# Deeper prefetch of the modulation-weight pieces, and folding their bias into the accumulation on the vector engine

A Trainium2 kernel in raw Bass, reviewed for correctness before it was run.

## The reference

~~~python
import jax, jax.numpy as jnp
from jax import lax
import numpy as np
D_MODEL = 1024
BATCH = 1
SEQ = 512
DEPTH = 1
GLA_HEADS = 4
GLA_DK = 64
GLA_DV = 128
GLA_LOWRANK = 16
GLA_GATE_NORM = 16.0
GLA_CHUNK = 64
SWA_HEADS = 8
SWA_KV_HEADS = 2
SWA_HD = 64
WINDOW = 128
ROPE_THETA = 500000.0
ROPE_DIMS = SWA_HD // 4
N_GROUPS = 4
EXPERTS_PER_GROUP = 8
TOP_K_IN_GROUP = 2
D_EXPERT = 256
EPS = 1e-6
GLA_WIDTH = GLA_HEADS * GLA_DV
SWA_WIDTH = SWA_HEADS * SWA_HD
MIX_WIDTH = GLA_WIDTH + SWA_WIDTH
IN_SIZES = (GLA_HEADS * GLA_DK,
            GLA_HEADS * GLA_DK,
            GLA_WIDTH,
            GLA_WIDTH,
            GLA_LOWRANK,
            SWA_WIDTH,
            SWA_KV_HEADS * SWA_HD,
            SWA_KV_HEADS * SWA_HD)
IN_WIDTH = sum(IN_SIZES)
kernel_name = "hymba_gla_swa_sink_hier_moe_adaln"
def rmsnorm(x, g):
    x32 = x.astype(jnp.float32)
    y = x32 * lax.rsqrt(jnp.mean(x32 * x32, axis=-1, keepdims=True) + EPS)
    return y.astype(x.dtype) * g
def rope_tables(positions):
    inv_freq = ROPE_THETA ** (-jnp.arange(0, ROPE_DIMS, 2, dtype=jnp.float32) / ROPE_DIMS)
    ang = positions.astype(jnp.float32)[..., None] * inv_freq
    return jnp.cos(ang)[:, :, None, :], jnp.sin(ang)[:, :, None, :]
def partial_rope(x, cos, sin):
    half = ROPE_DIMS // 2
    x32 = x.astype(jnp.float32)
    x1, x2, rest = x32[..., :half], x32[..., half:ROPE_DIMS], x32[..., ROPE_DIMS:]
    out = jnp.concatenate([x1 * cos - x2 * sin, x2 * cos + x1 * sin, rest], axis=-1)
    return out.astype(x.dtype)
def gla_mixer(q, k, v, g_out, a_low, w_a2, b_a2, gn_gain):
    B, S = q.shape[:2]
    nc, C, H, dk, dv = S // GLA_CHUNK, GLA_CHUNK, GLA_HEADS, GLA_DK, GLA_DV
    f32 = jnp.float32
    log_a = jax.nn.log_sigmoid((a_low @ w_a2 + b_a2).astype(f32)) / GLA_GATE_NORM
    log_a = log_a.reshape(B, nc, C, H, dk)
    qc = q.astype(f32).reshape(B, nc, C, H, dk) * (dk ** -0.5)
    kc = k.astype(f32).reshape(B, nc, C, H, dk)
    vc = v.astype(f32).reshape(B, nc, C, H, dv)
    b = jnp.cumsum(log_a, axis=2)
    b_last = b[:, :, -1:]
    q_dec = qc * jnp.exp(b)
    k_dec = kc * jnp.exp(-b)
    causal = jnp.tril(jnp.ones((C, C), dtype=bool))
    scores = jnp.einsum('bnthd,bnshd->bnhts', q_dec, k_dec)
    scores = jnp.where(causal, scores, 0.0)
    o_intra = jnp.einsum('bnhts,bnshe->bnthe', scores, vc)
    kv = jnp.einsum('bnshd,bnshe->bnhde', kc * jnp.exp(b_last - b), vc)
    decay = jnp.exp(b_last[:, :, 0])
    def step(state, inp):
        kv_n, dec_n = inp
        return dec_n[..., None] * state + kv_n, state
    s0 = jnp.zeros((B, H, dk, dv), f32)
    _, s_prev = lax.scan(step, s0, (jnp.moveaxis(kv, 1, 0), jnp.moveaxis(decay, 1, 0)))
    s_prev = jnp.moveaxis(s_prev, 0, 1)
    o_inter = jnp.einsum('bnthd,bnhde->bnthe', q_dec, s_prev)
    o = (o_intra + o_inter).reshape(B, S, H, dv)
    o = rmsnorm(o, gn_gain)
    o = o * jax.nn.silu(g_out.astype(f32).reshape(B, S, H, dv))
    return o.reshape(B, S, H * dv).astype(q.dtype)
def swa_sink_mixer(q, k, v, sinks, cos, sin):
    B, S = q.shape[:2]
    W, hd, Hkv = WINDOW, SWA_HD, SWA_KV_HEADS
    G = SWA_HEADS // Hkv
    nb = S // W
    q = partial_rope(q.reshape(B, S, SWA_HEADS, hd), cos, sin)
    k = partial_rope(k.reshape(B, S, Hkv, hd), cos, sin)
    qb = q.reshape(B, nb, W, Hkv, G, hd) * (hd ** -0.5)
    kb = k.reshape(B, nb, W, Hkv, hd)
    vb = v.reshape(B, nb, W, Hkv, hd)
    pad = ((0, 0), (1, 0), (0, 0), (0, 0), (0, 0))
    kk = jnp.concatenate([jnp.pad(kb, pad)[:, :-1], kb], axis=2)
    vv = jnp.concatenate([jnp.pad(vb, pad)[:, :-1], vb], axis=2)
    scores = jnp.einsum('bnqkgd,bnskd->bnkgqs', qb, kk).astype(jnp.float32)
    q_pos = jnp.arange(W)[:, None] + W
    k_pos = jnp.arange(2 * W)[None, :]
    rel = q_pos - k_pos
    band = (rel >= 0) & (rel < W)
    blk = jnp.arange(nb)[:, None, None]
    valid = band[None] & ((blk > 0) | (k_pos[None] >= W))
    scores = jnp.where(valid[None, :, None, None], scores, -jnp.inf)
    sink = jnp.broadcast_to(sinks.astype(jnp.float32).reshape(Hkv, G)[None, None, :, :, None, None],
                            scores.shape[:-1] + (1,))
    probs = jax.nn.softmax(jnp.concatenate([scores, sink], axis=-1), axis=-1)[..., :-1]
    out = jnp.einsum('bnkgqs,bnskd->bnqkgd', probs.astype(vv.dtype), vv)
    return out.reshape(B, S, SWA_HEADS * hd)
def hier_moe(h, w_grp, b_grp, w_exp, b_exp, w_gate, w_up, w_down):
    T = h.shape[0]
    grp_logits = (h @ w_grp + b_grp).astype(jnp.float32)
    grp_prob = jax.nn.softmax(grp_logits, axis=-1)
    grp_idx = jnp.argmax(grp_logits, axis=-1)
    grp_gate = jnp.take_along_axis(grp_prob, grp_idx[:, None], axis=1)[:, 0]
    exp_logits = (h @ w_exp + b_exp).astype(jnp.float32).reshape(T, N_GROUPS, EXPERTS_PER_GROUP)
    sel_logits = jnp.take_along_axis(exp_logits, grp_idx[:, None, None], axis=1)[:, 0]
    top_vals, top_idx = lax.top_k(sel_logits, TOP_K_IN_GROUP)
    top_w = jax.nn.softmax(top_vals, axis=-1) * grp_gate[:, None]
    within = jnp.sum(jax.nn.one_hot(top_idx, EXPERTS_PER_GROUP, dtype=jnp.float32) * top_w[..., None], axis=1)
    combine = (jax.nn.one_hot(grp_idx, N_GROUPS, dtype=jnp.float32)[:, :, None] * within[:, None, :]).astype(h.dtype)
    out = jnp.zeros_like(h)
    for gi in range(N_GROUPS):
        a = jnp.einsum('td,edf->tef', h, w_gate[gi])
        u = jnp.einsum('td,edf->tef', h, w_up[gi])
        act = jax.nn.silu(a) * u * combine[:, gi, :, None]
        out = out + jnp.einsum('tef,efd->td', act, w_down[gi])
    return out
def setup_inputs(seed: int = 0) -> dict:
    key = jax.random.key(seed)
    ks = jax.random.split(key, 24)
    D, L = D_MODEL, DEPTH
    nrm = lambda k, shape, s: jax.random.normal(k, shape, jnp.float32) * s
    return {
        "x": nrm(ks[0], (BATCH, SEQ, D), 1.0),
        "c": nrm(ks[1], (BATCH, D), 1.0),
        "positions": (jnp.arange(SEQ, dtype=jnp.int32)[None, :]
                      + jax.random.randint(ks[2], (BATCH, 1), 0, 1024, dtype=jnp.int32)),
        "ada_w": nrm(ks[3], (L, D, 6 * D), D ** -0.5),
        "ada_b": nrm(ks[4], (L, 6 * D), 0.02),
        "norm_mix_g": 1.0 + nrm(ks[5], (L, D), 0.02),
        "w_in": nrm(ks[6], (L, D, IN_WIDTH), D ** -0.5),
        "gla_w_a2": nrm(ks[7], (L, GLA_LOWRANK, GLA_HEADS * GLA_DK), GLA_LOWRANK ** -0.5),
        "gla_b_a2": nrm(ks[8], (L, GLA_HEADS * GLA_DK), 0.02),
        "gla_norm_g": 1.0 + nrm(ks[9], (L, GLA_HEADS, GLA_DV), 0.02),
        "swa_sinks": nrm(ks[10], (L, SWA_HEADS), 0.5),
        "w_out": nrm(ks[11], (L, MIX_WIDTH, D), MIX_WIDTH ** -0.5),
        "norm_ffn_g": 1.0 + nrm(ks[12], (L, D), 0.02),
        "w_grp": nrm(ks[13], (L, D, N_GROUPS), D ** -0.5),
        "b_grp": nrm(ks[14], (L, N_GROUPS), 0.01),
        "w_exp": nrm(ks[15], (L, D, N_GROUPS * EXPERTS_PER_GROUP), D ** -0.5),
        "b_exp": nrm(ks[16], (L, N_GROUPS * EXPERTS_PER_GROUP), 0.01),
        "w_gate": nrm(ks[17], (L, N_GROUPS, EXPERTS_PER_GROUP, D, D_EXPERT), D ** -0.5),
        "w_up": nrm(ks[18], (L, N_GROUPS, EXPERTS_PER_GROUP, D, D_EXPERT), D ** -0.5),
        "w_down": nrm(ks[19], (L, N_GROUPS, EXPERTS_PER_GROUP, D_EXPERT, D), D_EXPERT ** -0.5),
        "final_norm_g": 1.0 + nrm(ks[20], (D,), 0.02),
    }
def reference(x, c, positions, ada_w, ada_b, norm_mix_g, w_in, gla_w_a2, gla_b_a2, gla_norm_g,
              swa_sinks, w_out, norm_ffn_g, w_grp, b_grp, w_exp, b_exp, w_gate, w_up, w_down,
              final_norm_g):
    B, S, D = x.shape
    cos, sin = rope_tables(positions)
    c_act = jax.nn.silu(c)
    split_pts = [int(p) for p in np.cumsum(IN_SIZES)[:-1]]
    for l in range(DEPTH):
        mod = (c_act @ ada_w[l] + ada_b[l])[:, None, :]
        sh_a, sc_a, gt_a, sh_f, sc_f, gt_f = jnp.split(mod, 6, axis=-1)
        h = rmsnorm(x, norm_mix_g[l]) * (1.0 + sc_a) + sh_a
        proj = h @ w_in[l]
        g_q, g_k, g_v, g_g, g_a, s_q, s_k, s_v = jnp.split(proj, split_pts, axis=-1)
        o_gla = gla_mixer(g_q, g_k, g_v, g_g, g_a, gla_w_a2[l], gla_b_a2[l], gla_norm_g[l])
        o_swa = swa_sink_mixer(s_q, s_k, s_v, swa_sinks[l], cos, sin)
        mix = jnp.concatenate([o_gla, o_swa], axis=-1) @ w_out[l]
        x = x + gt_a * mix
        h = rmsnorm(x, norm_ffn_g[l]) * (1.0 + sc_f) + sh_f
        y = hier_moe(h.reshape(B * S, D), w_grp[l], b_grp[l], w_exp[l], b_exp[l],
                     w_gate[l], w_up[l], w_down[l]).reshape(B, S, D)
        x = x + gt_f * y
    return rmsnorm(x, final_norm_g)
_drawn_inputs = setup_inputs
def setup_inputs(seed=0):
    import zlib
    import numpy as np
    out = dict(_drawn_inputs(seed))
    spreads = {}
    factors = {'gla_b_a2': 5.789,
     'gla_norm_g': 7.24,
     'swa_sinks': 17.935,
     'b_grp': 20.055,
     'b_exp': 20.404,
     'final_norm_g': 9.08,
     'norm_ffn_g': 4.301}
    for name, (base, spread) in spreads.items():
        noise = np.random.default_rng([zlib.crc32(name.encode()), seed]).standard_normal(out[name].shape)
        drawn = base * np.exp(spread * noise) if base else spread * noise
        out[name] = __import__('jax').numpy.asarray(drawn.astype(out[name].dtype))
    for name, factor in factors.items():
        out[name] = (out[name] * factor).astype(out[name].dtype)
    return out
~~~

## The kernel before

This version passed the check below.

Parts that the change does not touch are left out, as marked.

~~~python
from contextlib import ExitStack
import numpy as np
import concourse.bass as bass
from concourse import mybir
P = 128
SEQ, D = 512, 1024
NB = SEQ // P
KD = D // P
GH, DK, DV, RANK = 4, 64, 128, 16
CHUNK = 64
SH, SKV, HD = 8, 2, 64
ROPE = HD // 4
HALF = ROPE // 2
THETA = 500000.0
NG, EPG = 4, 8
NE = NG * EPG
F = 256
FC = F // P
EPS = 1e-6
CQ, CK, CV, CG = 0, GH * DK, 2 * GH * DK, 2 * GH * DK + GH * DV
CA = CG + GH * DV
CSQ = CA + RANK
CSK = CSQ + SH * HD
CSV = CSK + SKV * HD
WIN = CSV + SKV * HD
CHUNKS = [(CA, CA + 512), (CA + 512, WIN), (CQ, CV), (CV, CG), (CG, CA)]
NCH = len(CHUNKS)
PARTS = [1, 0, 2, 4, 3, 5]
PC = 512
NPC = 2 * len(PARTS)
KH = KD // 2
TILE = 64
DEEP = SEQ // TILE - 1
ROWS = SEQ
XT = 2 * SEQ // TILE - 1
PAD = 8192
BIG = 1.0e30
SLOTS = 5
OUTS = 4
NT = NE + 1
NP = (NT + 1) // 2
F32, I32, U32 = mybir.dt.float32, mybir.dt.int32, mybir.dt.uint32
ALU = mybir.AluOpType
ACT = mybir.ActivationFunctionType
AX = mybir.AxisListType.X
def _projected(n, first, second, mods=()):
    last = n + 1 == NB
    return ([first, ("gla_decay", n), ("probs_turn", n), second, *mods, ("gla_operands", n)] +
            ([] if last else [("attn_turn", n + 1)]) + [("attn_value", n), ("gla_scores", n)] +
            ([("gate_scale", 0), ("mix_turn", 0)] if last else [("attn_score", n + 1)]) + [("gla_output", n)] +
            ([] if last else [("attn_exp", n + 1)]))
MIXER_ORDER = (
# ... lines 53 to 67 left out
     ("out_proj", 3, 0, 4), ("count", 1), ("places", 1), ("x_turn", 2), ("out_proj", 3, 0, 8), ("rows", 2), ("ids", 1),
     ("router", 2), ("out_proj", 3, 1, 8), ("norm2", 3), ("count", 2), ("x_turn", 3), ("places", 2), ("rows", 3),
     ("router", 3), ("ids", 2), ("count", 3), ("places", 3), ("ids", 3)]
)
FIRST = [0, 2, 1, 3] + list(range(4, NPC))
X_BANK = [4, 5, 6, 3, 4, 5, 6, 4]
SMALL = 16 * 9
CONSTS = 44
TURN = {s: n for n, s in enumerate(s for s in MIXER_ORDER if s[0] in ("proj", "mod"))}
def layer_kernel(nc, x, c, positions, ada_w, ada_b, norm_mix_g, w_in, gla_w_a2, gla_b_a2, gla_norm_g,
                 swa_sinks, w_out, norm_ffn_g, w_grp, b_grp, w_exp, b_exp, w_gate, w_up, w_down,
                 final_norm_g, out):
    h_rows = nc.dram_tensor("h_rows", [SEQ, D], F32, kind="Internal").ap()
    y_rows = nc.dram_tensor("y_rows", [2 * SEQ, D], F32, kind="Internal").ap()
    table = nc.dram_tensor("pair_table", [ROWS * NE, 1], I32, kind="Internal").ap()
    with ExitStack() as ctx:
        def sb(name, shape, dt=F32):
            return ctx.enter_context(nc.sbuf_tensor(name, shape, dt))
        def sem(name):
            return ctx.enter_context(nc.semaphore(name))
        CW = [hi - lo for lo, hi in CHUNKS]
        ring = sb("ring", [P, KD * WIN])
        at_c = {}
        off = 0
        for ch in (3, 4, 2, 0, 1):
            at_c[ch] = off
            off += KD * CW[ch]
        win_sb = [ring[:, at_c[ch]:at_c[ch] + KD * CW[ch]].rearrange("p (k n) -> p k n", k=KD)
                  for ch in range(NCH)]
        wide = sb("wide", [P, KD * D])
        ada_sb = [wide[:, i * KH * PC:(i + 1) * KH * PC].rearrange("p (k n) -> p k n", k=KH) for i in range(3)]
        o_ = 3 * KH * PC
        acc = wide[:, o_:o_ + 2 * PC].rearrange("p (a n) -> p a n", a=2)
        acc2 = wide[:, o_ + 2 * PC:o_ + 3 * PC]
        brow = wide[0:1, o_ + 3 * PC:o_ + 4 * PC]
        wout_sb = wide[:, :].rearrange("p (k n) -> p k n", k=KD)
        xres = sb("xres", [P, NB, D])
        hreg = sb("hreg", [P, KD * SEQ])
        hT = hreg[:, :].rearrange("p (k t) -> p k t", k=KD)
        proj = sb("proj", [P, NB, WIN])
        pflat = proj[:, :, :].rearrange("p b n -> p (b n)")
        scm = proj[:, :, 0:D]
        def shared(ch, start, size):
            return ring[:, at_c[ch] + start:at_c[ch] + start + size]
        probs = shared(0, 0, SH * 2 * P).rearrange("p (h s) -> p h s", h=SH)
        probsT = shared(0, SH * 2 * P, SH * 2 * P).rearrange("p (h c q) -> p h c q", h=SH, c=2)
        ropet = shared(0, 0, 4 * NB * 10 * HALF).rearrange("p (f b h d) -> p f b h d", f=4, b=NB, h=10)
        loga = shared(1, 0, NB * GH * DK).rearrange("p (b n) -> p b n", b=NB)
        lexp = shared(1, NB * GH * DK, NB * GH * DK).rearrange("p (b n) -> p b n", b=NB)
        gqT = shared(1, 1024, 512).rearrange("p (h t) -> p h t", h=GH)
        gqTm = shared(1, 1536, 512).rearrange("p (h t) -> p h t", h=GH)
        ebr = shared(2, 0, 512)
        enb = shared(2, 512, 256)
        krem = shared(2, 768, 256)
        qdup = shared(2, 1024, 512).rearrange("p (h c d) -> p h c d", h=GH, c=2)
        krm = shared(2, 1536, 512).rearrange("p (h c d) -> p h c d", h=GH, c=2)
        gkT = shared(2, 2048, 256).rearrange("p (h t) -> p h t", h=2)
        aT = shared(2, 2304, 512).rearrange("p (h t) -> p h t", h=GH)
        state = shared(2, 2816, 512).rearrange("p (h v) -> p h v", h=GH)
        kdec = shared(2, 3328, 256)
        osq = shared(2, 3584, 512)
        early = sb("early", [P, 2 * D])
        gt_a, mo_t = early[:, 0:D], early[:, D:2 * D]
        spare = sb("spare", [P, D])
        gt_f = sb("gt_f", [P, D])
        gla_g = sb("gla_g", [P, GH * DV])
        turned = sb("turned", [P, 4 * P + SKV * NB * P])
        sqT = turned[:, 0:4 * P].rearrange("p (h t) -> p h t", h=4)
        skT = turned[:, 4 * P:].rearrange("p (v b t) -> p v b t", v=SKV, b=NB)
        lowT = spare[0:32, 0:SEQ]
        wa2 = sb("wa2", [RANK + 1, GH * DK])
        fin_g = spare
        gt_fh = gt_f[:, 0:D // 2]
        ident = sb("ident", [P, P])
        causal = sb("causal", [P, P])
        u16 = sb("u16", [P, P])
        r16 = sb("r16", [P, P])
        ind16 = sb("ind16", [P, 2])
        blockm = sb("blockm", [P, P])
        band = sb("band", [P, 2 * P])
        ones = sb("ones", [P, P])
        ccol = sb("ccol", [P, KD])
        csil = sb("csil", [P, KD])
        mcol = sb("mcol", [P, 4, KD])
        ssq = sb("ssq", [P, 16])
        rstd = sb("rstd", [P, 16])
        halfm = sb("halfm", [P, 4])
        posi = sb("posi", [P, NB], I32)
        freq = sb("freq", [P, HALF])
        ang = sb("ang", [P, 3, NB * HALF])
        trig = sb("trig", [P, 2, NB * HALF])
        sinks = sb("sinks", [P, SH])
        sm = sb("sm", [P, 6, SH])
        dec = sb("dec", [P, 8])
        ps = [ctx.enter_context(nc.psum_tensor(f"ps{i}", [P, 512], F32)) for i in range(8)]
        consts, chain, c_in, x_in0 = (
            sem(n) for n in ('consts', 'chain', 'c_in', 'x_in0'))
        x_in1, x_in2, x_in3, pos_in = (
            sem(n) for n in ('x_in1', 'x_in2', 'x_in3', 'pos_in'))
        gain_in, small_in, ada_in0, ada_in1 = (
            sem(n) for n in ('gain_in', 'small_in', 'ada_in0', 'ada_in1'))
        ada_in2, brow_in, win_in0, win_in1 = (
            sem(n) for n in ('ada_in2', 'brow_in', 'win_in0', 'win_in1'))
        win_in2, win_in3, win_in4, wout_in = (
            sem(n) for n in ('win_in2', 'win_in3', 'win_in4', 'wout_in'))
        silu_e, ssq_ready, mean1_ready, rstd1_ready = (
            sem(n) for n in ('silu_e', 'ssq_ready', 'mean1_ready', 'rstd1_ready'))
        xs_ready, ada_rows, bias_added, acc_ready = (
            sem(n) for n in ('xs_ready', 'ada_rows', 'bias_added', 'acc_ready'))
        mod_col, col_vec, x_turned, h_dve = (
            sem(n) for n in ('mod_col', 'col_vec', 'x_turned', 'h_dve'))
        h_act = sem('h_act')
        turn_ready, turn_free, ang_ready, trig_ready = (
            sem(n) for n in ('turn_ready', 'turn_free', 'ang_ready', 'trig_ready'))
        rope_done, low_turned, low_ready, logit_ready = (
            sem(n) for n in ('rope_done', 'low_turned', 'low_ready', 'logit_ready'))
        logit_copied, negabs_ready, negabs_exp, ln_ready = (
            sem(n) for n in ('logit_copied', 'negabs_ready', 'negabs_exp', 'ln_ready'))
        loga_ready = sem('loga_ready')
        attn_turned, attn_copied, scores_ready, scores_masked = (
            sem(n) for n in ('attn_turned', 'attn_copied', 'scores_ready', 'scores_masked'))
        rowmax_ready, probs_ready, probs_scaled, probs_turned = (
            sem(n) for n in ('rowmax_ready', 'probs_ready', 'probs_scaled', 'probs_turned'))
        probs_copied, values_ready, attn_out = (
            sem(n) for n in ('probs_copied', 'values_ready', 'attn_out'))
        gla_logs, gla_exps, gla_ops, gla_turned = (
            sem(n) for n in ('gla_logs', 'gla_exps', 'gla_ops', 'gla_turned'))
        gla_q_copied, gla_k_copied, gla_scored, gla_masked = (
            sem(n) for n in ('gla_q_copied', 'gla_k_copied', 'gla_scored', 'gla_masked'))
        gla_kv, gla_state, gla_out, gla_squared = (
            sem(n) for n in ('gla_kv', 'gla_state', 'gla_out', 'gla_squared'))
        gla_mean, gla_rstd, gla_normed, gate_ready = (
            sem(n) for n in ('gla_mean', 'gla_rstd', 'gla_normed', 'gate_ready'))
        gate_scaled = sem('gate_scaled')
        mix_turned, mix_copied, out_proj_done, x1_done = (
            sem(n) for n in ('mix_turned', 'mix_copied', 'out_proj_done', 'x1_done'))
        squares2, mean2, rstd2, xn_ready = (
            sem(n) for n in ('squares2', 'mean2', 'rstd2', 'xn_ready'))
# ... lines 206 to 242 left out
        w_out_v = w_out.rearrange("l (k p) n -> p (l k) n", p=P)
        ada_v = ada_w.rearrange("l (p k) n -> p (l k) n", k=KD)
        x_v = x.rearrange("a (b p) d -> (a b) p d", p=P)
        out_v = out.rearrange("a (b p) d -> (a b) p d", p=P)
# ... lines 247 to 249 left out
        PART = KD * F
        part = [[ring[:, (3 * i + a) * PART:(3 * i + a + 1) * PART] for a in range(3)] for i in range(3)]
        part += [[wide[:, a * PART:(a + 1) * PART] for a in range(3)]]
        part += [[hreg[:, 0:PART], early[:, :], wide[:, 3 * PART:4 * PART]]]
        wg_sb = [t[0].rearrange("p (k f) -> p k f", k=KD) for t in part]
        wu_sb = [t[1].rearrange("p (k f) -> p k f", k=KD) for t in part]
# ... lines 256 to 269 left out
        NR = NG + NE
# ... lines 271 to 289 left out
        xtile_i = rt[:, 950:950 + 2 * XT].bitcast(I32).rearrange("p (a n) -> p a n", a=2)
        scat_ids = rt[:, 672:672 + NE].bitcast(I32)
        gath_ids = rt[:, 704:704 + NP].bitcast(I32)
        xids = rt[:, 724:728].bitcast(I32)
        xrun = rt[:, 736:736 + 4 * NE].rearrange("p (a n) -> p a n", a=4)
        xcol = rt[:, 864:864 + 4 * XT].rearrange("p (a n) -> p a n", a=4)
        EOFF = [0]
        def take(n):
            EOFF[0] += n
            return pflat[:, EOFF[0] - n:EOFF[0]]
        hg = [take(D) for i in range(2)]
        heT = [take(KD * P).rearrange("p (k t) -> p k t", k=KD) for i in range(2)]
        eo = [take(D // 2) for i in range(OUTS)]
        sg = [take(F)[TILE:P, :] for i in range(2)]
        eact = [take(F)[0:TILE, :] for i in range(2)]
        eactT = [take(FC * TILE).rearrange("p (c t) -> p c t", c=FC) for i in range(2)]
        xmask = take(XT * NE).rearrange("p (t n) -> p t n", t=XT)
        xdeep = take(DEEP * NE).rearrange("p (n m) -> p n m", n=NE)
        assert EOFF[0] <= NB * WIN
        padt = shared(1, 2048, ROWS * NE // P // 2).bitcast(I32)
        y_sb = [[ring[:, (2 * b + r) * D:(2 * b + r + 1) * D] for r in range(2)] for b in range(NB)]
        x_in = [x_in0, x_in1, x_in2, x_in3]
        y_in = [[y_in0, y_in1, y_in2, y_in3], x_in]
        block = ctx.enter_context(nc.Block())
        def bc(ap, shape):
            return ap.broadcast_to(shape)
        def score_place(h):
            return 3 + h % 2 + 2 * (h // 4), (h // 2 % 2) * 256
        def bank_of(stage):
            return stage[2] if stage[0:2] == ("proj", 0) else TURN[stage] % 2
        def logit_bank(b):
            return 3 if b else 7
        def place_bank(b):
            return 2 if b % 2 == 0 else 7
        def trig_b(i):
            return trig[:, i, :].rearrange("p (b d) -> p b d", b=NB).unsqueeze(2).broadcast_to([P, NB, 10, HALF])
        @block.sync
        def _(sp):
            sp.dma_start(ccol[:, :], c.rearrange("a (p k) -> (a p) k", k=KD)).then_inc(c_in, 16)
            ada_sem = [ada_in0, ada_in1, ada_in2]
            def piece(i):
                col = PARTS[i // 2] * D + (i % 2) * PC
                n = FIRST.index(i)
                for kh in range(2):
                    q = 2 * n + kh
                    if q >= 3:
                        sp.wait_ge(ada_rows, KH * (q - 2))
                    sp.dma_start(ada_sb[q % 3], ada_v[:, kh * KH:(kh + 1) * KH, col:col + PC])\
                        .then_inc(ada_sem[q % 3], 16)
                if n >= 1:
                    sp.wait_ge(bias_added, n)
                sp.dma_start(brow, ada_b[0:1, col:col + PC]).then_inc(brow_in, 16)
            def win(ch):
                lo, hi = CHUNKS[ch]
                sp.dma_start(win_sb[ch], w_in_v[:, :, lo:hi])\
                    .then_inc([win_in0, win_in1, win_in2, win_in3, win_in4][ch], 16)
            piece(0)
            for b in range(NB):
                sp.dma_start(xres[:, b, :], x_v[b]).then_inc(x_in[b], 16)
            piece(2)
            win(0)
            piece(1)
            piece(3)
            win(1)
            for i in range(4, 8):
                piece(i)
            win(2)
            piece(8)
            piece(9)
            win(3)
            piece(10)
            win(4)
            piece(11)
            sp.wait_ge(turn_ready, TURN[("mod", NPC - 1)] + 1)
            sp.dma_start(wout_sb[:, 0:4, :], w_out_v[:, 0:4, :]).then_inc(wout_in, 16)
            for kv in range(SKV):
                sp.dma_start(wout_sb[kv * HD:(kv + 1) * HD, 4:8, :],
                             w_out[0, GH * DV + kv * 4 * HD:GH * DV + (kv + 1) * 4 * HD, :]
                             .rearrange("(j d) n -> d j n", d=HD)).then_inc(wout_in, 16)
            def gates(e, u):
                sp.dma_start(part[u][0], gate_v[e]).then_inc(w_sem[u], 16)
                sp.dma_start(part[u][1], up_v[e]).then_inc(w_sem[u], 16)
            def downs(e, u):
                sp.dma_start(wd_sb[u], down_v[e]).then_inc(wd_sem[u], 16)
            def places_of(e, at, n):
                with nc.allow_non_contiguous_dma("one id a place"):
# ... lines 376 to 409 left out
            extra = sp.value_load(extra_i[0:1, 0:1], min_val=0, max_val=XT)
            with sp.If(extra > 1):
                sp.wait_ge(e_down, NT)
                sp.wait_ge(xidx_ready, 3)
                sp.sem_inc(ov_free, 1)
                with sp.Fori(1, extra) as m:
                    e = sp.value_load(xtile_i[0:1, 0, bass.ds(m, 1)], min_val=0, max_val=NE - 1)
                    at = sp.value_load(xtile_i[0:1, 1, bass.ds(m, 1)], min_val=0, max_val=DEEP * TILE * NE)
                    sp.wait_ge(ov_free, m + 0)
                    gates(e, NT % SLOTS)
                    downs(e, NT % SLOTS)
                    places_of(e, at, m)
                sp.wait_ge(ov_free, extra + 0)
                sp.sem_inc(ov_done, 1)
            for i in range(OUTS):
                sp.wait_ge(scat[i], 16 * len(range(i, NT, OUTS)))
            for b in range(NB):
                for r in range(2):
                    sp.dma_start(y_sb[b][r], y_rows[r * SEQ + b * P:r * SEQ + (b + 1) * P, :])\
                        .then_inc(y_in[r][b], 16)
            for b in range(NB):
                for i in range(2):
                    cols = slice(512 * i, 512 * (i + 1))
                    sp.wait_ge(ynorm, 2 * b + i + 1)
                    sp.dma_start(out_v[b][:, cols], xres[:, b, cols]).then_inc(out_done, 16)
            sp.wait_ge(out_done, 16 * 2 * NB)
        @block.gpsimd
        def _(pool):
            n_const = [0]
            def made(ins, wait=True):
                n_const[0] += 1
                ins.then_inc(consts, 1)
                if wait:
                    pool.wait_ge(consts, n_const[0])
            made(pool.memset(halfm[:, :], -0.5))
            made(pool.memset(ones[:, :], 1.0))
            made(pool.memset(ident[:, :], 0.0))
            made(pool.affine_select(out=ident[:, :], in_=ident[:, :], compare_op=ALU.not_equal, fill=1.0, base=0,
                                    pattern=[[-1, P]], channel_multiplier=1))
            for i in range(HALF):
                made(pool.memset(freq[:, i:i + 1], float(np.float32(THETA) ** np.float32(-2.0 * i / ROPE))), False)
            made(pool.memset(lowT[:, :], 1.0), False)
            for t, v in ((causal, 1.0), (u16, 1.0 / 16), (r16, 1.0 / 16), (blockm, 0.0), (ind16, 0.0),
                         (band, 0.0), (ustrict, 1.0)):
                made(pool.memset(t[:, :], v))
            for t in (causal, u16):
                made(pool.affine_select(out=t[:, :], in_=t[:, :], compare_op=ALU.is_ge, fill=0.0, base=0,
                                        pattern=[[1, P]], channel_multiplier=-1))
                made(pool.memset(t[0:CHUNK, CHUNK:P], 0.0))
            made(pool.affine_select(out=r16[:, :], in_=r16[:, :], compare_op=ALU.is_ge, fill=0.0, base=-1,
                                    pattern=[[-1, P]], channel_multiplier=1))
            made(pool.memset(r16[CHUNK:P, 0:CHUNK], 0.0))
            made(pool.affine_select(out=ustrict[:, :], in_=ustrict[:, :], compare_op=ALU.is_ge, fill=0.0, base=-1,
                                    pattern=[[1, P]], channel_multiplier=-1))
            made(pool.memset(blockm[0:CHUNK, 0:CHUNK], 1.0))
            made(pool.memset(blockm[CHUNK:P, CHUNK:P], 1.0))
            made(pool.memset(ind16[0:CHUNK, 0:1], 1.0 / 16))
            made(pool.memset(ind16[CHUNK:P, 1:2], 1.0 / 16))
            made(pool.affine_select(out=band[:, 0:P], in_=band[:, 0:P], compare_op=ALU.is_ge, fill=-BIG, base=-1,
                                    pattern=[[1, P]], channel_multiplier=-1))
            made(pool.affine_select(out=band[:, P:2 * P], in_=band[:, P:2 * P], compare_op=ALU.is_ge, fill=-BIG,
                                    base=0, pattern=[[-1, P]], channel_multiplier=1))
            imp = dict(allow_small_or_imprecise_dtypes=True)
            made(pool.iota(ekey[:, :], pattern=[[-1, NE]], base=NE, channel_multiplier=0, **imp))
            made(pool.iota(gkey[:, :], pattern=[[-1, NG]], base=NG, channel_multiplier=0, **imp))
            made(pool.memset(halves[:, 0:1], 1.0))
            made(pool.memset(halves[0:TILE, 0:1], 0.0))
            made(pool.memset(halves[:, 1:2], 2.0 * PAD + 1.0))
            made(pool.memset(halves[0:TILE, 1:2], 2.0 * PAD))
# ... lines 479 to 482 left out
            made(pool.tensor_scalar(pairv[:, :, 3:4], pairv[:, :, 3:4], float(SEQ), None, ALU.add))
            assert n_const[0] == CONSTS, n_const[0]
            def power(o, i, ready, n, done):
                pool.wait_ge(ready, n)
# ... lines 487 to 501 left out
            for st in MIXER_ORDER:
                if st[0] == "gla_output":
                    power(4, 4, gla_mean, st[1] + 1, gla_rstd)
                elif st[0] == "norm2":
                    power(8 + st[1], 1, mean2, st[1] + 1, rstd2)
                elif st[0] == "places" and st[1] < NB - 1:
                    record(st[1])
                elif st == ("out_proj", 3, 0, 4):
# ... lines 510 to 521 left out
            def hold():
                pool.sem_inc(dma_let, 1)
            def gather(from_ids, into, done):
                pool.indirect_dma_start(out=into, out_offset=None, in_=h_rows,
# ... lines 526 to 551 left out
            for n in range(NT):
                if n % 2 == 0 and n // 2 + 3 < NP:
                    gather_pair(n // 2 + 3)
                if n == NE:
# ... lines 556 to 560 left out
            with pool.If(extra > 1):
                for i in range(OUTS):
                    pool.wait_ge(scat[i], 16 * len(range(i, NT, OUTS)))
                with pool.Fori(1, extra) as m:
# ... lines 565 to 579 left out
                    pool.wait_ge(scat[NT % OUTS], (m + len(range(NT % OUTS, NT, OUTS))) * 16)
                    pool.sem_inc(ov_free, 1)
            for b in range(NB):
                power(8 + b, 1, y_mean, b + 1, y_rstd)
        @block.scalar
        def _(act):
            act.wait_ge(c_in, 16)
            act.activation(csil[:, :], ccol[:, :], ACT.Exp, scale=-1.0).then_inc(silu_e, 1)
            def few(o, i):
                act.dma_start(o, i).then_inc(small_in, 16)
            with nc.allow_non_contiguous_dma("column and broadcast loads of small vectors"):
                act.dma_start(posi[:, :], positions.rearrange("a (b p) -> p (a b)", p=P)).then_inc(pos_in, 16)
                act.dma_start(mcol[:, 2, :], norm_mix_g.rearrange("l (k p) -> p (l k)", p=P)).then_inc(gain_in, 16)
# ... lines 593 to 619 left out
            for st in MIXER_ORDER:
                kind = st[0]
                if kind in ("proj", "mod"):
# ... lines 623 to 630 left out
                    else:
                        i = st[1]
                        bank, half = ps[bank_of(st)], slice((i % 2) * PC, (i % 2 + 1) * PC)
                        rows = slice((i % 2) * TILE, (i % 2 + 1) * TILE)
                        if PARTS[i // 2] == 2:
# ... lines 636 to 711 left out
                elif kind == "out_proj":
                    b, i, ks = st[1:]
                    if ks < KD:
                        continue
                    if b == 0 and i == 0:
                        act.wait_ge(bias_summed, 1)
                    cols = slice(512 * i, 512 * (i + 1))
# ... lines 719 to 757 left out
                act.activation(eactT[u % 2], ps[6 + u % 2][:, 0:FC * TILE].rearrange("p (c t) -> p c t", c=FC),
                               ACT.Copy).then_inc(e_act_copied, 1)
            turn(0, 0)
            for n in range(NT):
                silu(n, n)
                if n % 2 and (n + 1) // 2 < NP:
                    turn((n + 1) // 2, (n + 1) // 2 % 2)
                hidden(n, n)
            act.wait_ge(extra_ready, 1)
            extra = act.value_load(extra_i[0:1, 0:1], min_val=0, max_val=XT)
            with act.If(extra > 1):
                with act.Fori(1, extra) as m:
                    turn(m + NP - 1, NP % 2)
                    silu(m + NT - 1, NT)
                    hidden(m + NT - 1, NT)
            act.wait_ge(squares2, 2 * NB)
            act.dma_start(fin_g[:, :], final_norm_g.unsqueeze(0).broadcast_to([P, D])).then_inc(fg_in, 16)
            for b in range(NB):
                for i in range(2):
                    cols = slice(512 * i, 512 * (i + 1))
                    act.wait_ge(y2_added, 2 * b + i + 1)
                    act.activation(y_sb[b][0][:, cols], xres[:, b, cols], ACT.Square, scale=D ** -0.5,
                                   accum_out=ssq[:, 8 + 4 * i + b:9 + 4 * i + b]).then_inc(y_squared, 1)
        @block.vector
        def _(dve):
            links = [0]
            def link(ins):
                links[0] += 1
                ins.then_inc(chain, 1)
                dve.wait_ge(chain, links[0])
            dve.wait_ge(silu_e, 1)
            link(dve.tensor_scalar(csil[:, :], csil[:, :], 1.0, None, ALU.add))
            link(dve.reciprocal(csil[:, :], csil[:, :]))
            link(dve.tensor_tensor(csil[:, :], csil[:, :], ccol[:, :], ALU.mult))
            ada_sem = [ada_in0, ada_in1, ada_in2]
            def piece(i):
                n = FIRST.index(i)
                a = acc[:, n % 2, :]
                if i >= 6:
                    last = i - 2 if PARTS[(i - 2) // 2] not in (3, 4) else (i - 2) // 2 * 2 + 1
                    dve.wait_ge(turn_ready, TURN[("mod", last)] + 1)
                elif n >= 2:
                    dve.wait_ge(mod_col, n - 1)
                for k in range(KD):
                    q = 2 * n + k // KH
                    if k % KH == 0:
                        dve.wait_ge(ada_sem[q % 3], 16 * (q // 3 + 1))
                    w = ada_sb[q % 3][:, k % KH, :]
                    to = a if k % 2 == 0 else acc2
                    if k == 1 and n >= 1:
                        dve.wait_ge(acc_ready, n)
                    if k < 2:
                        dve.tensor_scalar(to, w, csil[:, k:k + 1], None, ALU.mult).then_inc(ada_rows, 1)
                    else:
                        dve.wait_ge(ada_rows, KD * n + k - 1)
                        dve.scalar_tensor_tensor(out=to, in0=w, scalar=csil[:, k:k + 1], in1=to,
                                                 op0=ALU.mult, op1=ALU.add).then_inc(ada_rows, 1)
                dve.wait_ge(brow_in, 16 * (n + 1))
                dve.wait_ge(ada_rows, KD * n + KD - 1)
                dve.tensor_tensor(a[0:1, :], a[0:1, :], brow, ALU.add).then_inc(bias_added, 1)
                dve.wait_ge(ada_rows, KD * (n + 1))
                dve.wait_ge(bias_added, n + 1)
                dve.tensor_tensor(a, a, acc2, ALU.add).then_inc(acc_ready, 1)
            piece(0)
            dve.wait_ge(ssq_ready, NB)
            dve.tensor_scalar(ssq[:, 0:NB], ssq[:, 0:NB], 1.0 / D, EPS, ALU.mult, ALU.add).then_inc(mean1_ready, 1)
            for half in range(2):
                if half == 0:
                    piece(2)
                    dve.wait_ge(gain_in, 16)
                else:
                    piece(1)
                    piece(3)
                cols = slice(4 * half, 4 * half + 4)
                dve.wait_ge(mod_col, 2 * half + 2)
                link(dve.tensor_copy(mcol[:, 0:2, cols],
                                     ps[7][:, 0:2 * KD].rearrange("p (a k) -> p a k", a=2)[:, :, cols]))
                dve.scalar_tensor_tensor(out=mcol[:, 3, cols], in0=mcol[:, 0, cols], scalar=1.0, in1=mcol[:, 2, cols],
                                         op0=ALU.add, op1=ALU.mult).then_inc(col_vec, 1)
                dve.wait_ge(col_vec, half + 1)
                for k in (4 * half, 4 * half + 2):
                    dve.wait_ge(x_turned, k + 1)
                    dve.tensor_scalar(hT[:, k, :], ps[X_BANK[k]][:, :], mcol[:, 3, k:k + 1], mcol[:, 1, k:k + 1],
                                      ALU.mult, ALU.add).then_inc(h_dve, 1)
            dve.wait_ge(consts, CONSTS)
            dve.wait_ge(pos_in, 16)
            a3 = [ang[:, i, :].rearrange("p (b d) -> p b d", b=NB) for i in range(3)]
            link(dve.tensor_copy(trig[:, 0, 0:NB], posi[:, :]))
            link(dve.tensor_tensor(a3[0], trig[:, 0, 0:NB].unsqueeze(2).broadcast_to([P, NB, HALF]),
                                   freq[:, :].unsqueeze(1).broadcast_to([P, NB, HALF]), ALU.mult))
            magic = 1.5 * 2 ** 23
            link(dve.tensor_scalar(ang[:, 1, :], ang[:, 0, :], float(1 / (2 * np.pi)), magic, ALU.mult, ALU.add))
            link(dve.tensor_scalar(ang[:, 1, :], ang[:, 1, :], -magic, None, ALU.add))
            for part in (6.25, 0.03125, 0.001953125, float(2 * np.pi - 6.283203125)):
                link(dve.scalar_tensor_tensor(out=ang[:, 0, :], in0=ang[:, 1, :], scalar=-part, in1=ang[:, 0, :],
                                              op0=ALU.mult, op1=ALU.add))
# ... lines 854 to 856 left out
            dve.tensor_scalar(ang[:, 1, :], ang[:, 1, :], float(np.pi / 2), None, ALU.add).then_inc(ang_ready, 1)
            col = lambda o: rt[:, o:o + NB]
            by_block = lambda o: rt[:, o:o + NB * NE].rearrange("p (b n) -> p b n", b=NB)
            eg = rt[:, 0:NB * NG].rearrange("p (b n) -> p b n", b=NB)
            gmax, gate, t1, t2, e12 = col(16), col(20), col(24), col(28), col(32)
            cnt, oh1, oh2 = by_block(64), by_block(192), by_block(320)
            ohs = rt[:, 192:192 + 2 * NB * NE].rearrange("p (r b n) -> p r b n", r=2, b=NB)
# ... lines 864 to 866 left out
            def kbest(b, r):
                return rt[:, 640 + NB * r + b:641 + NB * r + b]
            two = rt[:, 512:512 + 2 * NE].rearrange("p (r n) -> p r n", r=2)
            gk, kmax = rt[:, 576:576 + NG], rt[:, 608:609]
# ... lines 871 to 1104 left out
            def list_extras():
# ... lines 1106 to 1123 left out
                link(dve.tensor_reduce(gate, eg, AX, ALU.add))
                link(dve.tensor_scalar(col(36), e12, 1.0, None, ALU.add))
                link(dve.tensor_tensor(col(36), col(36), gate, ALU.mult))
                link(dve.reciprocal(topw[:, 0, :], col(36)))
                dve.tensor_tensor(topw[:, 1, :], topw[:, 0, :], e12, ALU.mult)
            def turn(n, i):
# ... lines 1130 to 1142 left out
            for n in range(NT):
                product(n, n)
                if n % 2 and (n + 1) // 2 < NP:
                    turn((n + 1) // 2, (n + 1) // 2 % 2)
                if n:
# ... lines 1148 to 1189 left out
        def _(pe):
# ... lines 1191 to 1195 left out
            def sum_columns(i):
                n = FIRST.index(i)
                pe.wait_ge(acc_ready, n + 1)
                for j in range(4):
                    o = (i // 2) * KD + (i % 2) * 4 + j
# ... lines 1201 to 1203 left out
            def project(st, ks):
                ch, b = st[1:]
                for k in ks:
                    mm = pe.matmul(ps[bank_of(st)][:, 0:CW[ch]], hT[:, k, b * P:(b + 1) * P], win_sb[ch][:, k, :],
                                   start=k == 0, stop=k == KD - 1)
                return mm
            sum_columns(0)
            pe.wait_ge(xs_ready, NB)
# ... lines 1212 to 1230 left out
            for st in MIXER_ORDER:
                kind = st[0]
                if kind == "proj":
                    ch, b = st[1:]
                    r = TURN[st]
                    if b == 0 and ch >= 1:
                        pe.wait_ge([win_in0, win_in1, win_in2, win_in3, win_in4][ch], 16)
                    if r >= 2 and ch >= 1:
                        pe.wait_ge(turn_free, r - 1)
                    done = 0 if ch else 4 if b else 7
                    project(st, range(done, KD)).then_inc(turn_ready, 1)
                elif kind == "mod":
# ... lines 1243 to 1245 left out
                    if PARTS[i // 2] in (3, 4):
                        pe.wait_ge(acc_ready, i + 1)
                        for k in range(KD):
                            mm = pe.matmul(bank[:, k:k + 1],
                                           acc.rearrange("p a n -> p (a n)").rearrange("p (q k) -> p k q", k=KD)[:, k, :],
                                           ones[:, 0:1], start=True, stop=True)
                    else:
                        pe.wait_ge(acc_ready, i + 1)
                        mm = pe.matmul(bank[:, :], ones[:, :], acc[:, i % 2, :], start=True, stop=True)
                    mm.then_inc(turn_ready, 1)
# ... lines 1256 to 1412 left out
                elif kind == "ids":
# ... lines 1414 to 1417 left out
                    for r in range(2):
                        mm = pe.matmul(ps[4][:, 0:2 * NE], marks[:, b % 2, r, :], named[:, b % 2, r, :],
                                       start=b == 0 and r == 0, stop=b == NB - 1 and r == 1)
                    mm.then_inc(ids_summed, 1)
                elif kind == "gla_output":
# ... lines 1423 to 1486 left out
            for n in range(NT):
# ... lines 1488 to 1490 left out
                gate_up(2 + n % 2, n % SLOTS, heT[n // 2 % 2][:, :, (n % 2) * TILE:(n % 2 + 1) * TILE], e_gate_up,
                        4 * (n // 2) + 1 if n % 2 == 0 else 0)
                if n % 2 and (n + 1) // 2 < NP:
                    turn((n + 1) // 2, (n + 1) // 2 % 2, (n + 1) // 4 + 1)
                if n:
# ... lines 1496 to 1501 left out
            with pe.If(extra > 1):
                pe.wait_ge(e_out, NT)
                s, i = NT % SLOTS, NT % 2
                with pe.Fori(1, extra) as m:
# ... lines 1506 to 1510 left out
                    pe.wait_ge(e_act, m + NT)
                    pe.sem_inc(pe_let, 1)
                    turn_hidden(6 + i, eact[i], e_act_turned)
                    pe.wait_ge(e_act_copied, m + NT)
                    pe.wait_ge(wd_sem[s], (m + len(range(s, NT, SLOTS))) * 16)
                    down_tile(4 + i, s, eactT[i], e_down)
_INS = ["x", "c", "positions", "ada_w", "ada_b", "norm_mix_g", "w_in", "gla_w_a2", "gla_b_a2", "gla_norm_g",
        "swa_sinks", "w_out", "norm_ffn_g", "w_grp", "b_grp", "w_exp", "b_exp", "w_gate", "w_up", "w_down",
        "final_norm_g"]
def kernel(**inputs):
# ... lines 1521 to 1524 left out
    for name in _INS:
        a = np.ascontiguousarray(inputs[name])
        arrays[f"in_{name}"] = a
        args.append(nc.dram_tensor(f"in_{name}", a.shape, mybir.dt.from_np(a.dtype), kind="ExternalInput").ap())
    out = nc.dram_tensor("out_x", [1, SEQ, D], F32, kind="ExternalOutput").ap()
    layer_kernel(nc, *args, out)
    r = run_bass_kernel_spmd(nc, [arrays], core_ids=[0])
    return r.results[0]["out_x"]
~~~

## The change

The change lets the first modulation weights stream earlier. It adds two one-time landing buffers in the columns of `proj` that no projection has filled yet, so five half-pieces can be in flight before the three-buffer rotation takes over. It also removes the separate one-row bias add. `brow` becomes a full 128-partition tile, zeroed once by GpSimd and refilled in row 0 by DMA, and the second weight row of each piece adds it through `scalar_tensor_tensor`, which frees `brow` early for the next piece.

~~~diff
--- before.py
+++ after.py
@@ -98,16 +98,18 @@
         ada_sb = [wide[:, i * KH * PC:(i + 1) * KH * PC].rearrange("p (k n) -> p k n", k=KH) for i in range(3)]
         o_ = 3 * KH * PC
         acc = wide[:, o_:o_ + 2 * PC].rearrange("p (a n) -> p a n", a=2)
         acc2 = wide[:, o_ + 2 * PC:o_ + 3 * PC]
-        brow = wide[0:1, o_ + 3 * PC:o_ + 4 * PC]
+        brow = wide[:, o_ + 3 * PC:o_ + 4 * PC]
         wout_sb = wide[:, :].rearrange("p (k n) -> p k n", k=KD)
         xres = sb("xres", [P, NB, D])
         hreg = sb("hreg", [P, KD * SEQ])
         hT = hreg[:, :].rearrange("p (k t) -> p k t", k=KD)
         proj = sb("proj", [P, NB, WIN])
         pflat = proj[:, :, :].rearrange("p b n -> p (b n)")
         scm = proj[:, :, 0:D]
+        ada_sb += [proj[:, :, D + i * PC:D + (i + 1) * PC] for i in range(2)]
+        assert KH == NB
         def shared(ch, start, size):
             return ring[:, at_c[ch] + start:at_c[ch] + start + size]
         probs = shared(0, 0, SH * 2 * P).rearrange("p (h s) -> p h s", h=SH)
         probsT = shared(0, SH * 2 * P, SH * 2 * P).rearrange("p (h c q) -> p h c q", h=SH, c=2)
@@ -167,8 +169,10 @@
         gain_in, small_in, ada_in0, ada_in1 = (
             sem(n) for n in ('gain_in', 'small_in', 'ada_in0', 'ada_in1'))
         ada_in2, brow_in, win_in0, win_in1 = (
             sem(n) for n in ('ada_in2', 'brow_in', 'win_in0', 'win_in1'))
+        ada_in3, ada_in4, brow_set = (
+            sem(n) for n in ('ada_in3', 'ada_in4', 'brow_set'))
         win_in2, win_in3, win_in4, wout_in = (
             sem(n) for n in ('win_in2', 'win_in3', 'win_in4', 'wout_in'))
         silu_e, ssq_ready, mean1_ready, rstd1_ready = (
             sem(n) for n in ('silu_e', 'ssq_ready', 'mean1_ready', 'rstd1_ready'))
@@ -320,26 +324,34 @@
         def logit_bank(b):
             return 3 if b else 7
         def place_bank(b):
             return 2 if b % 2 == 0 else 7
+        def ada_buf(q):
+            return q if q < 5 else (q - 5) % 3
+        def ada_use(q):
+            return 1 if q < 5 else (q - 5) // 3 + 2
         def trig_b(i):
             return trig[:, i, :].rearrange("p (b d) -> p b d", b=NB).unsqueeze(2).broadcast_to([P, NB, 10, HALF])
         @block.sync
         def _(sp):
             sp.dma_start(ccol[:, :], c.rearrange("a (p k) -> (a p) k", k=KD)).then_inc(c_in, 16)
-            ada_sem = [ada_in0, ada_in1, ada_in2]
+            ada_sem = [ada_in0, ada_in1, ada_in2, ada_in3, ada_in4]
             def piece(i):
                 col = PARTS[i // 2] * D + (i % 2) * PC
                 n = FIRST.index(i)
                 for kh in range(2):
                     q = 2 * n + kh
-                    if q >= 3:
+                    if q >= 8:
                         sp.wait_ge(ada_rows, KH * (q - 2))
-                    sp.dma_start(ada_sb[q % 3], ada_v[:, kh * KH:(kh + 1) * KH, col:col + PC])\
-                        .then_inc(ada_sem[q % 3], 16)
+                    elif q >= 5:
+                        sp.wait_ge(ada_rows, KH * (q - 4))
+                    sp.dma_start(ada_sb[ada_buf(q)], ada_v[:, kh * KH:(kh + 1) * KH, col:col + PC])\
+                        .then_inc(ada_sem[ada_buf(q)], 16)
                 if n >= 1:
                     sp.wait_ge(bias_added, n)
-                sp.dma_start(brow, ada_b[0:1, col:col + PC]).then_inc(brow_in, 16)
+                else:
+                    sp.wait_ge(brow_set, 1)
+                sp.dma_start(brow[0:1, :], ada_b[0:1, col:col + PC]).then_inc(brow_in, 16)
             def win(ch):
                 lo, hi = CHUNKS[ch]
                 sp.dma_start(win_sb[ch], w_in_v[:, :, lo:hi])\
                     .then_inc([win_in0, win_in1, win_in2, win_in3, win_in4][ch], 16)
@@ -440,8 +452,9 @@
                 n_const[0] += 1
                 ins.then_inc(consts, 1)
                 if wait:
                     pool.wait_ge(consts, n_const[0])
+            pool.memset(brow, 0.0).then_inc(brow_set, 1)
             made(pool.memset(halfm[:, :], -0.5))
             made(pool.memset(ones[:, :], 1.0))
             made(pool.memset(ident[:, :], 0.0))
             made(pool.affine_select(out=ident[:, :], in_=ident[:, :], compare_op=ALU.not_equal, fill=1.0, base=0,
@@ -788,9 +801,9 @@
             dve.wait_ge(silu_e, 1)
             link(dve.tensor_scalar(csil[:, :], csil[:, :], 1.0, None, ALU.add))
             link(dve.reciprocal(csil[:, :], csil[:, :]))
             link(dve.tensor_tensor(csil[:, :], csil[:, :], ccol[:, :], ALU.mult))
-            ada_sem = [ada_in0, ada_in1, ada_in2]
+            ada_sem = [ada_in0, ada_in1, ada_in2, ada_in3, ada_in4]
             def piece(i):
                 n = FIRST.index(i)
                 a = acc[:, n % 2, :]
                 if i >= 6:
@@ -800,24 +813,26 @@
                     dve.wait_ge(mod_col, n - 1)
                 for k in range(KD):
                     q = 2 * n + k // KH
                     if k % KH == 0:
-                        dve.wait_ge(ada_sem[q % 3], 16 * (q // 3 + 1))
-                    w = ada_sb[q % 3][:, k % KH, :]
+                        dve.wait_ge(ada_sem[ada_buf(q)], 16 * ada_use(q))
+                    w = ada_sb[ada_buf(q)][:, k % KH, :]
                     to = a if k % 2 == 0 else acc2
-                    if k == 1 and n >= 1:
-                        dve.wait_ge(acc_ready, n)
-                    if k < 2:
+                    if k == 0:
                         dve.tensor_scalar(to, w, csil[:, k:k + 1], None, ALU.mult).then_inc(ada_rows, 1)
+                    elif k == 1:
+                        if n >= 1:
+                            dve.wait_ge(acc_ready, n)
+                        dve.wait_ge(brow_in, 16 * (n + 1))
+                        dve.scalar_tensor_tensor(out=to, in0=w, scalar=csil[:, k:k + 1], in1=brow,
+                                                 op0=ALU.mult, op1=ALU.add).then_inc(ada_rows, 1)
                     else:
                         dve.wait_ge(ada_rows, KD * n + k - 1)
+                        if k == 2:
+                            dve.sem_inc(bias_added, 1)
                         dve.scalar_tensor_tensor(out=to, in0=w, scalar=csil[:, k:k + 1], in1=to,
                                                  op0=ALU.mult, op1=ALU.add).then_inc(ada_rows, 1)
-                dve.wait_ge(brow_in, 16 * (n + 1))
-                dve.wait_ge(ada_rows, KD * n + KD - 1)
-                dve.tensor_tensor(a[0:1, :], a[0:1, :], brow, ALU.add).then_inc(bias_added, 1)
                 dve.wait_ge(ada_rows, KD * (n + 1))
-                dve.wait_ge(bias_added, n + 1)
                 dve.tensor_tensor(a, a, acc2, ALU.add).then_inc(acc_ready, 1)
             piece(0)
             dve.wait_ge(ssq_ready, NB)
             dve.tensor_scalar(ssq[:, 0:NB], ssq[:, 0:NB], 1.0 / D, EPS, ALU.mult, ALU.add).then_inc(mean1_ready, 1)
~~~

## The check

The check is the build for the chip, then a run in the instruction-level simulator with its race detector on. The run must end, and the outputs must be finite and agree with the reference within bounds. The ways it can end:

A. it passes
B. a data race: two accesses to the same memory (SBUF, PSUM or DRAM) that nothing orders, a PSUM bank conflict among them
C. a semaphore race: a wait that different increments can meet, or an increment or clear that is not ordered with a wait and can change what the wait sees
D. deadlock or hang: instructions wait on each other for ever, whether the build finds the cycle, the simulator stops, or the run times out
E. NaN or inf turns up in an output or on the way
F. wrong values: finite, but they differ from the reference by more than the check allows
G. a read of memory that was never written or still holds another tile's data, or an access out of bounds
H. the build refuses the kernel: no space, an operand or instruction that the hardware rules do not allow, or a check of the builder such as low-precision accumulation
I. the chip stops the program with an error

## The review, before the run

**Rotation of the weight buffers.** `ada_buf` sends q=0..4 to buffers 0..4 and q=5,6,7,8 to 0,1,2,0.
- q=5 overwrites q=0 and needs `ada_rows` 4; `KH * (q - 4)` gives 4. q=6 needs 8 and q=7 needs 12, and both match.
- From q=8 the previous user is q-3, which needs `KH * (q - 2)`: 24 for q=8, exact.
- `ada_use` gives 1 for q<5, 2 for q=5..7 and 3 for q=8..10, which matches the DMA count on each semaphore. Safe.

**Buffers inside `proj`.** They cover columns 1024..2047 of 2320, and [P, 4, 512] matches the DMA source because `KH == NB`. `scm` holds columns 0..1023, so there is no overlap.
- They are used only for q=3 and q=4, in DVE trips n=1 and n=2.
- The projection results that later overwrite them need all of `hT`. That needs the second half of `mcol`, then `mod_col`, then `acc_ready` of n=2 and n=3. Each `acc_ready` add follows `dve.wait_ge(ada_rows, KD * (n + 1))`, so the reads are ordered first.
- An early scratch use of these columns in the omitted lines cannot be excluded, but none is visible.

**`brow` initialisation.** `brow` is columns 7680..8191 of `wide`, exactly the end.
- The memset signals `brow_set`, SP waits for it before the first row DMA, and DVE waits for `brow_in`. Partitions 1..127 are therefore written and ordered before any read.
- The memset bypasses `made`, so `CONSTS` is unchanged.
- The bias enters `acc2` in partition 0 only. The ones-matmuls add it once, as before.

**`brow` reuse.** This is the doubtful place. The reader is now the k=1 instruction, whose completion raises `ada_rows` to `KD*n + 2`. The release is at k=2:

`dve.wait_ge(ada_rows, KD * n + k - 1)` then `dve.sem_inc(bias_added, 1)`.

With k=2 that wait is for `KD*n + 1`, which proves only that k=0 finished. It was sized for the accumulator dependency, two rows back. The standalone `sem_inc` is not attached to the k=1 read. The Trainium skill's PSUM page says a sequencer-only increment can fire once earlier work is dispatched, without waiting for it to complete. So `bias_added` can rise while k=1 is still reading `brow`.

The next question is whether SP has another order before it rewrites row 0:
- Piece n=1: q=2 and q=3 have no `ada_rows` wait, so only `bias_added >= 1` protects the n=0 read, which needs `ada_rows` 2. Nothing supplies it.
- Piece n=2: q=5 waits for 4; the n=1 read needs 10. Not covered.
- Piece n=3: q=7 waits for 12; the n=2 read needs 18. Not covered.
- Piece n=4: q=9 waits for 28; the n=3 read needs 26. Covered, and so are all later pieces.

The deeper prefetch thus removes the incidental cover for the first three refills. The old code attached `then_inc(bias_added, 1)` to the instruction that read `brow`. The same loop waits on `acc_ready` before k=1 reuses `acc2`, so the kernel elsewhere does not trust DVE program order even for a write after a read. Releasing at k=3, where the wait is `KD*n + 2`, would close it. In wall time the DMA latency probably hides the overlap, so values would likely stay right, but a race detector looks for ordering.

**Deadlock.** DVE k=1 of piece n needs the row DMA. That DMA needs `bias_added >= n` and at most `ada_rows` 8n-4, both supplied by piece n-1. No cycle.

**Semaphores.** Row DMA n+1 cannot be issued until DVE has passed its `brow_in` wait for n, so each value has one meaning. `bias_added` rises once a trip.

**Operands and numerics.** All operands are fp32 and start at partition 0, and shapes are [128, 512]. Only the summation order changes.

**Least trust:** the `sem_inc(bias_added, 1)` at k == 2.

Chances: A 0.25, B 0.64, C 0.03, D 0.02, E 0.01, F 0.02, G 0.01, H 0.02, I 0.00.

Forecast: B

## The result

The version failed with a data race.

~~~text
RaceCondition: Single-core race (core 0)
WRITE(wide) without proper synchronization with prior op READ(wide) which is DVE instruction #5, but this WRITE is only synchronized with DVE instructions through #4. The current op is SDMA packets on HWDGE queue of SP (qSPDynamicHW) engines 0 (#10 on engine 0).
Prior Instruction I-1333 : DVE TensorScalarPtr wait:S[brow_in]>=16 out=[dt.float32@wide_set+7168:[[8192, 128], [1, 512]]] in=[dt.float32@wide_set+512:[[8192, 128], [1, 512]], dt.float32@csil_set+1:[[8, 128], [1, 1]], dt.float32@wide_set+7680:[[8192, 128], [1, 512]]] op0=AluOpType.mult reverse0=False op1=AluOpType.add reverse1=False apply_transpose=False is_tensor_scalar_addr=False is_scalar_tensor_tensor=True is_tensor_tensor_scan=False negate_second_output=False  update:S[ada_rows]++1
Current Instruction I-64 :  SP DMACopy wait:S[bias_added]>=1 out=[dt.float32@wide_set+7680:[[8192, 1], [1, 512]]] in=[dt.float32@in_ada_b_set:[[512, 1], [1, 512]]] queue=qSPDynamicHW mode=Copy oob_is_err=True cce_op=AluOpType.bypass single_packet=False ant_dge_precooked=True  update:S[brow_in]+=16
~~~

## The repair

A later version passed the same check. Against the failing version:

~~~diff
--- before.py
+++ after.py
@@ -170,20 +170,20 @@
             sem(n) for n in ('gain_in', 'small_in', 'ada_in0', 'ada_in1'))
         ada_in2, brow_in, win_in0, win_in1 = (
             sem(n) for n in ('ada_in2', 'brow_in', 'win_in0', 'win_in1'))
         ada_in3, ada_in4, brow_set = (
             sem(n) for n in ('ada_in3', 'ada_in4', 'brow_set'))
         win_in2, win_in3, win_in4, wout_in = (
             sem(n) for n in ('win_in2', 'win_in3', 'win_in4', 'wout_in'))
         silu_e, ssq_ready, mean1_ready, rstd1_ready = (
             sem(n) for n in ('silu_e', 'ssq_ready', 'mean1_ready', 'rstd1_ready'))
-        xs_ready, ada_rows, bias_added, acc_ready = (
-            sem(n) for n in ('xs_ready', 'ada_rows', 'bias_added', 'acc_ready'))
+        xs_ready, ada_rows, acc_ready = (
+            sem(n) for n in ('xs_ready', 'ada_rows', 'acc_ready'))
         mod_col, col_vec, x_turned, h_dve = (
             sem(n) for n in ('mod_col', 'col_vec', 'x_turned', 'h_dve'))
         h_act = sem('h_act')
         turn_ready, turn_free, ang_ready, trig_ready = (
             sem(n) for n in ('turn_ready', 'turn_free', 'ang_ready', 'trig_ready'))
         rope_done, low_turned, low_ready, logit_ready = (
             sem(n) for n in ('rope_done', 'low_turned', 'low_ready', 'logit_ready'))
         logit_copied, negabs_ready, negabs_exp, ln_ready = (
             sem(n) for n in ('logit_copied', 'negabs_ready', 'negabs_exp', 'ln_ready'))
@@ -341,19 +341,19 @@
                 for kh in range(2):
                     q = 2 * n + kh
                     if q >= 8:
                         sp.wait_ge(ada_rows, KH * (q - 2))
                     elif q >= 5:
                         sp.wait_ge(ada_rows, KH * (q - 4))
                     sp.dma_start(ada_sb[ada_buf(q)], ada_v[:, kh * KH:(kh + 1) * KH, col:col + PC])\
                         .then_inc(ada_sem[ada_buf(q)], 16)
                 if n >= 1:
-                    sp.wait_ge(bias_added, n)
+                    sp.wait_ge(ada_rows, KD * (n - 1) + 2)
                 else:
                     sp.wait_ge(brow_set, 1)
                 sp.dma_start(brow[0:1, :], ada_b[0:1, col:col + PC]).then_inc(brow_in, 16)
             def win(ch):
                 lo, hi = CHUNKS[ch]
                 sp.dma_start(win_sb[ch], w_in_v[:, :, lo:hi])\
                     .then_inc([win_in0, win_in1, win_in2, win_in3, win_in4][ch], 16)
             piece(0)
             for b in range(NB):
@@ -821,20 +821,18 @@
                         dve.tensor_scalar(to, w, csil[:, k:k + 1], None, ALU.mult).then_inc(ada_rows, 1)
                     elif k == 1:
                         if n >= 1:
                             dve.wait_ge(acc_ready, n)
                         dve.wait_ge(brow_in, 16 * (n + 1))
                         dve.scalar_tensor_tensor(out=to, in0=w, scalar=csil[:, k:k + 1], in1=brow,
                                                  op0=ALU.mult, op1=ALU.add).then_inc(ada_rows, 1)
                     else:
                         dve.wait_ge(ada_rows, KD * n + k - 1)
-                        if k == 2:
-                            dve.sem_inc(bias_added, 1)
                         dve.scalar_tensor_tensor(out=to, in0=w, scalar=csil[:, k:k + 1], in1=to,
                                                  op0=ALU.mult, op1=ALU.add).then_inc(ada_rows, 1)
                 dve.wait_ge(ada_rows, KD * (n + 1))
                 dve.tensor_tensor(a, a, acc2, ALU.add).then_inc(acc_ready, 1)
             piece(0)
             dve.wait_ge(ssq_ready, NB)
             dve.tensor_scalar(ssq[:, 0:NB], ssq[:, 0:NB], 1.0 / D, EPS, ALU.mult, ALU.add).then_inc(mean1_ready, 1)
             for half in range(2):
                 if half == 0:
~~~

## Which parts matter

Each of these was run through the same check:

- only the part of the repair at lines 350 to 350 (from `sp.wait_ge(bias_added, n)`) of the failing version: passed the check
- only the part of the repair at lines 830 to 831 (from `if k == 2:`) of the failing version: deadlocked ("DeadlockException: Deadlock detected! / simulate(): machine quiescent with 25 timeline(s) still parked — deadlock: /   core 0 I-1355: parked on SemWait { wait: SyncWait { sync_type: semaphore, id: 113, ant_name: Some("brow_in"), wait_mode: sem_ge_imm, wait_value: Some(32), wait_reg: None }, receive_overhead_ns: 7 }")

## Why

The fault is the release of `brow`. Its reader is now the k=1 instruction, `scalar_tensor_tensor(out=to, ..., in1=brow, ...)`. Its release comes one trip later, at k=2:

`dve.wait_ge(ada_rows, KD * n + k - 1)` followed by `dve.sem_inc(bias_added, 1)`.

With k=2 the wait is for `KD*n + 1`. Each row instruction raises `ada_rows` by one when it completes, so that value proves only that k=0 is done. The k=1 read is proved done only at `KD*n + 2`. The `sem_inc` is a separate instruction, not attached to the reader. SP then waits `sp.wait_ge(bias_added, n)` and refills row 0 of `brow`.

The message fits this count. The three `link` instructions on `csil` are DVE #1 to #3, k=0 of the first piece is #4, and k=1 is #5. The prior read confirms it:
- It waits `brow_in>=16`, so n=0.
- It reads `wide` at 512, which is row 1 of `ada_sb[0]`, and `csil` column 1.
- It reads `wide` at 7680, which is `brow`, and writes 7168, which is `acc2`.

The current write waits `bias_added>=1` and goes to 7680, so it is SP's row load for n=1. "Only synchronized with DVE instructions through #4" is the wait for one row, stated in instruction numbers.

Nothing else ordered the pair. In piece n=1 the half-pieces are q=2 and q=3, and neither waits on `ada_rows`. The old rule would have made q=3 wait for `KH * 1` = 4, which covers the needed 2. By the same arithmetic the refills for n=2 (wait 4, needed 10) and n=3 (wait 12, needed 18) were also exposed. From n=4 on, q=9 waits for 28 against 26. The tool stopped at the first pair, so no run shows the other two.

The repair line that matters is `sp.wait_ge(ada_rows, KD * (n - 1) + 2)`. It waits for the increment that the k=1 read of piece n-1 itself carries, so the write follows the completed read for every n from 1 on. This is a cure: it adds the missing order and hides nothing from the checker. Applied alone, it passed, with the early `sem_inc` still present but no longer waited for in the lines shown.

Deleting the `sem_inc` alone deadlocked. In code order, SP reaches `sp.wait_ge(bias_added, n)` with n=1 before it starts the second row load. DVE, in piece n=1, reaches `dve.wait_ge(brow_in, 16 * (n + 1))`, a wait for 32, before its k=1 instruction. DVE waits for SP's second load, and SP waits for an increment that no remaining line shown makes. So that deletion is tidying, safe only once SP no longer waits on `bias_added`. Dropping the name `bias_added` is tidying too, and was not run alone.

The prefetch buffers, `ada_buf`, `ada_use` and the `brow` memset are unchanged in the passing version. They are not the defect, although the relaxed waits removed cover that would have hidden it.

Two things stay open. One is whether the overlap ever changed a value. The other is whether, on a chip, k=1 could still be held at its `brow_in` wait when the `sem_inc` runs.

## On a chip

Harm is possible: the Trainium skill's PSUM page says a sequencer-only increment can fire once earlier engine work is dispatched, so the load could replace row 0 of `brow` while k=1 is still reading it and put the next piece's bias into this one. That rests on the skill page and the code; no chip run is shown, and how often the load would win is not known.

## The review in hindsight

The review was right and chose the right letter. The deciding step was evaluating the wait with numbers: "With k=2 that wait is for `KD*n + 1`, which proves only that k=0 finished." It then looked for another order between the read and the refill, piece by piece, and found none for the first three refills. The tool reported the first of those.

One remark was not worked out: "In wall time the DMA latency probably hides the overlap, so values would likely stay right". The Trainium skill gives about 600 ns to first byte on the SP path (DMA: Bandwidth & Descriptors) and 691 ns for a 512-element fp32 `tensor_tensor`. It gives no figure for `scalar_tensor_tensor`, and these two are too close to settle the remark; the same DMA page's floor of about 800 ns for a tiny HBM transfer leans the review's way without proving it. The remark did not change the forecast.

Its suggested fix, releasing at k=3, where the wait is `KD*n + 2`, is not run. The actual repair uses the same count on the SP side.

## What to carry to other kernels

When a buffer's reader moves to another instruction, recompute what its release proves: put the trip number into the wait before the release and check that the count includes the reader itself. Prefer a release that the reading instruction carries on completion, or a wait on the count that the reader raises, over a standalone increment behind an older wait. When prefetch is deepened, list what else the relaxed waits were ordering, because they may have been covering another buffer. Before deleting a release, give its waiter another wait that proves the same order; a waiter left on the old semaphore can wait for ever, and one simply removed leaves the buffer unordered unless another wait already covers it.
